# A change to a kernel

A Trainium2 kernel in Tile for eight cores. Each change is traced through the code before it is run; then its result is given, and at the end why.

## The inputs

From the reference program:

~~~python
D_MODEL = 1024
BATCH = 1
SEQ = 1024
DEPTH = 1
D_CONV = D_MODEL
CONV_K = 3
HEAD_DIM = 64
N_HEADS = 16
N_KV_HEADS = 4
GROUP = N_HEADS // N_KV_HEADS
D_ATTN = N_HEADS * HEAD_DIM
D_KV = N_KV_HEADS * HEAD_DIM
WINDOW = 128
BLOCK = 128
ROT_DIM = HEAD_DIM // 4
ROPE_THETA = 500000.0
ATTN_SCALE = 1.0 / math.sqrt(HEAD_DIM)
NEG_INF = -1e30
D_FF = ((8 * D_MODEL // 3 + 255) // 256) * 256
EPS = 1e-5
IN_WIDTHS = (D_CONV, D_CONV, D_CONV, D_ATTN, D_KV, D_KV, D_MODEL, D_MODEL)
N_IN = sum(IN_WIDTHS)
SPLIT_POINTS = tuple(int(v) for v in np.cumsum(IN_WIDTHS)[:-1])
kernel_name = "hybrid_gated_conv_swa_sink_block"
_drawn_inputs = setup_float32
def setup_float32(seed: int = 0) -> dict:
    key = jax.random.key(0)
    ks = jax.random.split(key, 13)
    f32 = jnp.float32
    def w(k, shape, fan_in):
        return jax.random.normal(k, shape, f32) * (fan_in ** -0.5)
    def gain(k, shape):
        return 1.0 + 0.05 * jax.random.normal(k, shape, f32)
    return {
        "x": jax.random.normal(ks[0], (BATCH, SEQ, D_MODEL), f32),
        "g_mix": gain(ks[1], (DEPTH, D_MODEL)),
        "w_in": w(ks[2], (DEPTH, D_MODEL, N_IN), D_MODEL),
        "conv_w": w(ks[3], (DEPTH, CONV_K, D_CONV), CONV_K),
        "attn_sinks": 0.5 * jax.random.normal(ks[4], (DEPTH, N_HEADS), f32),
        "w_conv_out": w(ks[5], (DEPTH, D_CONV, D_MODEL), D_CONV),
        "w_attn_out": w(ks[6], (DEPTH, D_ATTN, D_MODEL), D_ATTN),
        "w_o": w(ks[7], (DEPTH, D_MODEL, D_MODEL), D_MODEL),
        "g_ffn": gain(ks[8], (DEPTH, D_MODEL)),
        "w_gate_up": w(ks[9], (DEPTH, D_MODEL, 2 * D_FF), D_MODEL),
        "w_down": w(ks[10], (DEPTH, D_FF, D_MODEL), D_FF),
        "g_final": gain(ks[11], (D_MODEL,)),
    }
def setup_float32(seed=0):
    import zlib
    import numpy as np
    out = dict(_drawn_inputs(seed))
    spreads = {}
    factors = {'attn_sinks': 8.0}
    for name, (base, spread) in spreads.items():
        noise = np.random.default_rng([zlib.crc32(name.encode()), seed]).standard_normal(out[name].shape)
        drawn = base * np.exp(spread * noise) if base else spread * noise
        out[name] = __import__('jax').numpy.asarray(drawn.astype(out[name].dtype))
    for name, factor in factors.items():
        out[name] = (out[name] * factor).astype(out[name].dtype)
    return out
def setup_inputs():
    return {k: jnp.asarray(v).astype(jnp.bfloat16) for k, v in setup_float32(0).items()}
~~~

## The kernel

This version passes the check below.

~~~python
import math
import numpy as np
import ml_dtypes
from concourse import mybir, bass
from concourse.libnrt import (
    PhysicalAddress,
    get_dma_mask_from_physical,
    logical_to_physical_core_id,
)
AF = mybir.ActivationFunctionType
ALU = mybir.AluOpType
BF = mybir.dt.bfloat16
F32 = mybir.dt.float32
EPS = 1e-5
DFF = 2816
HF = DFF // 2
NT = HF // 128
def input_shard_spec():
    return {}
def _tables():
    cst0 = np.zeros((128, 384), np.float32)
    cst0[:, 256:384] = np.roll(np.eye(128), 64, axis=1)
    cst0[:, 0:128] = np.eye(128)
    for b in (0, 64):
        for i in range(8):
            cst0[b + 8 + i, 128 + b + i] = -1.0
            cst0[b + i, 128 + b + 8 + i] = 1.0
    cst1 = np.zeros((8, 128, 1288), np.float32)
    inv = 500000.0 ** (-np.arange(0, 16, 2, dtype=np.float32) / 16)
    q = np.arange(128)[:, None]
    j = np.arange(256)[None, :]
    rel = q + 128 - j
    ok = (rel >= 0) & (rel < 128)
    for c in range(8):
        g = c // 2
        pos = np.arange(384, dtype=np.float32) + (256 * g - 128)
        pos = np.maximum(pos, 0)
        ang = pos[None, :] * inv[:, None]
        cst1[c, :, 0:384] = 1.0
        for b in (0, 64):
            cst1[c, b : b + 8, 0:384] = np.cos(ang)
            cst1[c, b + 8 : b + 16, 0:384] = np.cos(ang)
            cst1[c, b : b + 8, 384:768] = np.sin(ang)
            cst1[c, b + 8 : b + 16, 384:768] = np.sin(ang)
        okA = ok & ((j >= 128) | (g > 0))
        cst1[c, :, 768:1024] = np.where(okA, 0.0, -1e30)
        cst1[c, :, 1024:1280] = np.where(ok, 0.0, -1e30)
        cst1[c, :, 1280:1288] = 1.0 if g > 0 else 0.0
    bf = ml_dtypes.bfloat16
    return cst0.astype(bf), cst1.reshape(8 * 128, 1288).astype(bf)
def kernel(tc, ins, outs):
    nc = tc.nc
    out = outs[0]
    cst0_np, cst1_np = _tables()
    cst0_d = nc.inline_tensor(cst0_np, name="cst0_tab")
    cst1_d = nc.inline_tensor(cst1_np, name="cst1_tab")
    pid = nc.sync.partition_id()
    h = pid % 2
    row0 = (pid // 2) * 256
    SYNC = mybir.DependencyInfo(mybir.DependencyClass.Sync, mybir.DependencyReason.DATA)
    loads = []
    DEPTH = 4
    def load(dst, src):
        d = nc.sync.dma_start(out=dst, in_=src)
        if len(loads) >= DEPTH:
            tc.add_manual_dep(d.ins, loads[-DEPTH].ins.name, SYNC, reason="queue depth")
        loads.append(d)
        return d
    import contextlib
    with contextlib.ExitStack() as st:
        pool = st.enter_context(tc.sbuf_pool(name="sb", bufs=1))
        rot = st.enter_context(tc.sbuf_pool(name="rot", bufs=2))
        w8p = st.enter_context(tc.sbuf_pool(name="w8p", bufs=11))
        psp = st.enter_context(tc.tile_pool(name="ps", bufs=8, space=bass.MemoryType.PSUM))
        def ps(dtype=F32):
            n = 512 if dtype == F32 else 1024
            return psp.tile([128, n], dtype, name="pst", tag="ps")
        def sb(shape, dtype=BF, name=None):
            return pool.tile(shape, dtype, name=name)
        def w8(shape):
            return w8p.tile(shape, BF, name="w8", tag="w8")
        attF = sb([128, 8, 128], name="attF")
        cyF = sb([128, 8, 128], name="cyF")
        gcF = sb([128, 8, 128], name="gcF")
        gaF = sb([128, 8, 128], name="gaF")
        xp = sb([128, 8, 128], name="xp")
        rsp = sb([128, 128], F32, name="rsp")
        rz = sb([128, 1024], name="rz")
        outF = sb([128, 8, 1024], name="outF")
        nc.vector.memset(outF[:].rearrange("p a b -> p (a b)").bitcast(F32), 0.0)
        nhalf = sb([128, 128], F32, name="nhalf")
        nc.gpsimd.memset(nhalf[:], -0.5)
        cst0 = sb([128, 384], name="cst0")
        nc.scalar.dma_start(out=cst0[:], in_=cst0_d[:, :])
        ident = cst0[:, 0:128]
        perm = cst0[:, 128:256]
        swap = cst0[:, 256:384]
        vec = sb([28, 128], name="vec")
        nc.scalar.dma_start(out=vec[0:8, :], in_=ins["g_mix"][0].rearrange("(a b) -> a b", b=128))
        nc.scalar.dma_start(out=vec[8:16, :], in_=ins["g_ffn"][0].rearrange("(a b) -> a b", b=128))
        X = ins["x"][0]
        xA = sb([128, 1024], name="xA")
        xB = sb([128, 1024], name="xB")
        xH = sb([128, 1024], name="xH")
        load(xA[:], X[bass.ds(row0, 128), :])
        load(xB[:], X[bass.ds(row0 + 128, 128), :])
        for k in range(3):
            nc.sync.dma_start(
                out=vec[16 + 4 * k : 20 + 4 * k, :],
                in_=ins["conv_w"][0][k, bass.ds(h * 512, 512)].rearrange("(a b) -> a b", b=128),
            )
        W = ins["w_in"][0].rearrange("(k p) n -> p k n", p=128)
        def seg(name, off, size, pieces):
            t = w8([128, 8, size]) if size == 512 else sb([128, 8, size], name=name)
            w = size // pieces
            def go(i):
                load(t[:, :, i * w : (i + 1) * w], W[:, :, bass.ds(h * size + (off + i * w), w)])
            return t, go
        wq, go_q = seg("wq", 3072, 512, 1)
        wk, go_k = seg("wk", 4096, 128, 1)
        wv, go_v = seg("wv", 4352, 128, 1)
        wcx, go_cx = seg("wcx", 2048, 512, 2)
        wcc, go_cc = seg("wcc", 1024, 512, 2)
        wcb, go_cb = seg("wcb", 0, 512, 2)
        wgc, go_gc = seg("wgc", 4608, 512, 2)
        wga, go_ga = seg("wga", 5632, 512, 2)
        for k0 in (0, 4):
            load(wq[:, k0 : k0 + 4, :], W[:, k0 : k0 + 4, bass.ds(h * 512 + 3072, 512)])
        load(xH[:], X[bass.ds((row0 + 896) % 1024, 128), :])
        go_k(0)
        go_v(0)
        cst1 = sb([128, 1288], name="cst1")
        load(cst1[:], cst1_d[bass.ds(pid * 128, 128), :])
        sinkb = sb([128, 8], name="sinkb")
        nc.sync.dma_start(
            out=sinkb[:], in_=ins["attn_sinks"][0, bass.ds(h * 8, 8)].partition_broadcast(128)
        )
        for i in range(2):
            go_cx(i)
            go_cc(i)
            go_cb(i)
        for i in range(2):
            go_gc(i)
        for i in range(2):
            go_ga(i)
        def mid_w(name):
            src = ins[name][0].rearrange("(k p) n -> p k n", p=128)
            res = []
            for half in range(2):
                t = w8([128, 4, 1024])
                for e in range(2):
                    k0 = half * 4 + e * 2
                    load(t[:, 2 * e : 2 * e + 2, :], src[:, k0 : k0 + 2, :])
                res.append(t)
            return lambda k, lo, n: res[k // 4][:, k % 4, lo : lo + n]
        Wc = mid_w("w_conv_out")
        Wa = mid_w("w_attn_out")
        xO = sb([128, 1024], name="xO")
        load(xO[:], X[bass.ds(pid * 128, 128), :])
        Wo = mid_w("w_o")
        GU = ins["w_gate_up"][0].rearrange("(k p) n -> p k n", p=128)
        gus = [[], []]
        for c0, w in ((0, 512), (512, 512), (1024, 384)):
            ts = [w8([128, 8, w]) for _ in range(2)]
            for lo in range(0, w, 256):
                n = min(256, w - lo)
                for e in range(2):
                    load(ts[e][:, :, lo : lo + n], GU[:, :, bass.ds(h * HF + (e * DFF + c0 + lo), n)])
            for e in range(2):
                gus[e].append(ts[e])
        Wg = lambda k, i: gus[0][i // 4][:, k, (i % 4) * 128 : (i % 4) * 128 + 128]
        Wu = lambda k, i: gus[1][i // 4][:, k, (i % 4) * 128 : (i % 4) * 128 + 128]
        wd_s = ins["w_down"][0]
        wds = []
        for i0, n in ((0, 4), (4, 4), (8, 3)):
            t = w8([128, n, 1024])
            for e in range(0, n, 2):
                m = min(2, n - e)
                load(
                    t[:, e : e + m, :],
                    wd_s[bass.ds(h * HF + (i0 + e) * 128, m * 128), :].rearrange("(k p) n -> p k n", p=128),
                )
            wds.append(t)
        Wd = lambda i, c: wds[i // 4][:, i % 4, c * 512 : (c + 1) * 512]
        gfin = sb([128, 1024], name="gfin")
        load(gfin[:], ins["g_final"][:].partition_broadcast(128))
        pt = ps(BF)
        nc.tensor.transpose(pt[:, 0:28], vec[:, :], ident[0:28, 0:28])
        gv = sb([128, 28], F32, name="gv")
        nc.vector.tensor_copy(gv[:], pt[:, 0:28])
        hT = sb([128, 8, 384], name="hT")
        for n, (xt, col) in enumerate(((xA, 128), (xB, 256), (xH, 0))):
            ms = sb([128, 1], F32, name=f"ms{n}")
            junk = rot.tile([128, 1024], BF, name="junk", bufs=1)
            if n == 1:
                nc.vector.tensor_tensor_reduce(
                    out=junk[:], in0=xt[:], in1=xt[:], scale=1.0 / 1024, scalar=0.0,
                    op0=ALU.mult, op1=ALU.add, accum_out=ms[:],
                )
            else:
                nc.scalar.activation(junk[:], xt[:], AF.Square, scale=1.0 / 32, accum_out=ms[:])
            rs = sb([128, 1], F32, name=f"rs{n}")
            nc.gpsimd.tensor_scalar(ms[:], ms[:], EPS, None, op0=ALU.add)
            nc.gpsimd.tensor_tensor(rs[:], ms[:], nhalf[:, 0:1], op=ALU.pow)
            dg = sb([128, 128], name=f"dg{n}")
            nc.vector.tensor_scalar(dg[:], ident, rs[:], None, op0=ALU.mult)
            for hf in range(2):
                p = ps()
                pv = p[:].rearrange("p (a b) -> p a b", b=128)
                for kk in range(4):
                    k = hf * 4 + kk
                    nc.tensor.matmul(
                        pv[:, kk, :], lhsT=xt[:, k * 128 : (k + 1) * 128], rhs=dg[:],
                        start=True, stop=True,
                    )
                if hf == 0:
                    nc.vector.tensor_tensor(
                        hT[:, 0:4, col : col + 128], pv,
                        gv[:, 0:4].unsqueeze(2).to_broadcast([128, 4, 128]), op=ALU.mult,
                    )
                else:
                    for kk in range(4):
                        nc.scalar.mul(hT[:, 4 + kk, col : col + 128], pv[:, kk, :], gv[:, 4 + kk : 5 + kk])
        qr = sb([128, 4, 256], name="qr")
        kr = sb([128, 384], name="kr")
        vb = sb([128, 3, 128], name="vb")
        C = cst1[:, 0:384]
        S = cst1[:, 384:768]
        def rope(dst, src, lo, n):
            p2 = ps()
            nc.tensor.matmul(p2[:, 0:n], lhsT=perm, rhs=src, start=True, stop=True)
            t2 = rot.tile([128, 384], BF, name="ropet")
            nc.vector.tensor_tensor(t2[:, 0:n], p2[:, 0:n], S[:, lo : lo + n], op=ALU.mult)
            nc.vector.tensor_tensor(dst, src, C[:, lo : lo + n], op=ALU.mult)
            nc.vector.tensor_tensor(dst, dst, t2[:, 0:n], op=ALU.add)
        for j in range(4):
            p = ps()
            for k in range(8):
                nc.tensor.matmul(
                    p[:, 0:256],
                    lhsT=wq[:, k, j * 128 : (j + 1) * 128],
                    rhs=hT[:, k, 128:384], start=(k == 0), stop=(k == 7),
                )
            qb = rot.tile([128, 256], BF, name="qb")
            nc.scalar.copy(qb[:], p[:, 0:256])
            rope(qr[:, j, :], qb[:], 128, 256)
        p = ps()
        for k in range(8):
            nc.tensor.matmul(p[:, 0:384], lhsT=wk[:, k, :], rhs=hT[:, k, :], start=(k == 0), stop=(k == 7))
        kb = sb([128, 384], name="kb")
        nc.scalar.mul(kb[:], p[:, 0:384], 0.125)
        rope(kr[:], kb[:], 0, 384)
        ks = sb([128, 384], name="ks")
        p = ps()
        nc.tensor.matmul(p[:, 0:384], lhsT=swap, rhs=kr[:], start=True, stop=True)
        nc.scalar.copy(ks[:], p[:, 0:384])
        p = ps()
        for r in range(3):
            for k in range(8):
                nc.tensor.matmul(
                    p[:, r * 128 : (r + 1) * 128], lhsT=hT[:, k, r * 128 : (r + 1) * 128],
                    rhs=wv[:, k, :], start=(k == 0), stop=(k == 7),
                )
        nc.scalar.mul(vb[:].rearrange("p a b -> p (a b)"), p[:, 0:384], 0.5)
        sinkf = sb([128, 8], F32, name="sinkf")
        nc.vector.tensor_copy(sinkf[:], sinkb[:])
        flag = sb([128, 1], F32, name="flag")
        nc.vector.tensor_copy(flag[:], cst1[:, 1280:1281])
        att = sb([128, 2, 4, 128], name="att")
        cy = sb([128, 2, 4, 128], name="cy")
        gcs = sb([128, 2, 4, 128], name="gcs")
        gas = sb([128, 2, 4, 128], name="gas")
        def attn_scores(j):
            mx = rot.tile([128, 4], F32, name="mx", bufs=4)
            res = []
            for e in range(2):
                p = ps()
                lo = 64 * e
                for b in range(2):
                    nc.tensor.matmul(
                        p[:, b * 256 : (b + 1) * 256],
                        lhsT=qr[lo : lo + 64, j, b * 128 : (b + 1) * 128],
                        rhs=(kr if e == j // 2 else ks)[lo : lo + 64, b * 128 : b * 128 + 256],
                        start=True, stop=True,
                    )
                tt = rot.tile([128, 2, 256], F32, name="tt", bufs=3)
                sk = sinkf[:, 2 * j + e : 2 * j + e + 1]
                for b in range(2):
                    nc.vector.tensor_tensor_reduce(
                        out=tt[:, b, :], in0=p[:, b * 256 : (b + 1) * 256],
                        in1=cst1[:, 768 + 256 * b : 1024 + 256 * b], scale=1.0, scalar=sk,
                        op0=ALU.add, op1=ALU.max, accum_out=mx[:, 2 * e + b : 2 * e + b + 1],
                    )
                res.append(tt)
            ngm = rot.tile([128, 4], F32, name="ngm", bufs=4)
            nc.vector.tensor_scalar(ngm[:], mx[:], -1.0, None, op0=ALU.mult)
            es = rot.tile([128, 4], F32, name="es", bufs=4)
            nc.vector.tensor_tensor(
                es[:].rearrange("p (e b) -> p e b", e=2),
                ngm[:].rearrange("p (e b) -> p e b", e=2),
                sinkf[:, 2 * j : 2 * j + 2].unsqueeze(2).to_broadcast([128, 2, 2]),
                op=ALU.add,
            )
            pr = rot.tile([128, 4, 256], BF, name="pr", bufs=3)
            sm = rot.tile([128, 4], F32, name="sm", bufs=4)
            for e in range(2):
                for b in range(2):
                    i = 2 * e + b
                    nc.scalar.activation(
                        pr[:, i, :], res[e][:, b, :], AF.Exp, bias=ngm[:, i : i + 1], scale=1.0,
                        accum_out=sm[:, i : i + 1],
                    )
            nc.scalar.activation(es[:], es[:], AF.Exp)
            nc.vector.tensor_tensor(sm[:], sm[:], es[:], op=ALU.add)
            nc.vector.reciprocal(sm[:], sm[:])
            for i in range(4):
                nc.vector.tensor_scalar(pr[:, i, :], pr[:, i, :], sm[:, i : i + 1], None, op0=ALU.mult)
            return pr
        def attn_out(j, pr):
            p = ps(BF)
            for i in range(4):
                for kb_ in range(2):
                    n = 2 * i + kb_
                    nc.tensor.transpose(
                        p[:, n * 128 : (n + 1) * 128], pr[:, i, kb_ * 128 : (kb_ + 1) * 128], ident
                    )
            pT = rot.tile([128, 8, 128], BF, name="pT")
            nc.vector.tensor_copy(pT[:].rearrange("p a b -> p (a b)"), p[:])
            o = ps()
            for e in range(2):
                lo = 64 * e
                for b in range(2):
                    for kb_ in range(2):
                        nc.tensor.matmul(
                            o[lo : lo + 64, b * 128 : (b + 1) * 128],
                            lhsT=vb[:, b + kb_, 64 * (j // 2) : 64 * (j // 2) + 64],
                            rhs=pT[:, 4 * e + 2 * b + kb_, :],
                            start=(kb_ == 0), stop=(kb_ == 1),
                        )
            nc.scalar.copy(att[:, :, j, :], o[:, 0:256].rearrange("p (b r) -> p b r", b=2))
        def conv(t):
            cs = slice(t * 128, (t + 1) * 128)
            pcx, pcc, pcb = ps(), ps(), ps()
            for w, p, lo in ((wcx, pcx, 126), (wcc, pcc, 126), (wcb, pcb, 128)):
                for k in range(8):
                    nc.tensor.matmul(
                        p[:, 0 : 384 - lo], lhsT=w[:, k, cs], rhs=hT[:, k, lo:384],
                        start=(k == 0), stop=(k == 7),
                    )
            cxs = rot.tile([128, 258], BF, name="cxs")
            nc.scalar.copy(cxs[:], pcx[:, 0:258])
            u = rot.tile([128, 258], BF, name="u")
            nc.vector.tensor_tensor(u[:], pcc[:, 0:258], cxs[:], op=ALU.mult)
            nc.vector.tensor_scalar(u[:, 0:2], u[:, 0:2], flag[:], None, op0=ALU.mult)
            y = rot.tile([128, 256], BF, name="y")
            wc = lambda i: gv[:, 16 + 4 * i + t : 17 + 4 * i + t]
            nc.vector.tensor_scalar(y[:], u[:, 0:256], wc(0), None, op0=ALU.mult)
            nc.vector.scalar_tensor_tensor(y[:], in0=u[:, 1:257], scalar=wc(1), in1=y[:], op0=ALU.mult, op1=ALU.add)
            nc.vector.scalar_tensor_tensor(y[:], in0=u[:, 2:258], scalar=wc(2), in1=y[:], op0=ALU.mult, op1=ALU.add)
            nc.vector.scalar_tensor_tensor(
                cy[:, :, t, :], in0=pcb[:, 0:256].rearrange("p (b r) -> p b r", b=2), scalar=0.5,
                in1=y[:].rearrange("p (b r) -> p b r", b=2), op0=ALU.mult, op1=ALU.mult,
            )
        def gates(w, dst):
            for t in (0, 2):
                p = ps()
                for e in range(2):
                    for k in range(8):
                        nc.tensor.matmul(
                            p[:, e * 256 : (e + 1) * 256], lhsT=w[:, k, (t + e) * 128 : (t + e + 1) * 128],
                            rhs=hT[:, k, 128:384], start=(k == 0), stop=(k == 7),
                        )
                nc.scalar.activation(
                    dst[:, :, t : t + 2, :], p[:].rearrange("p (t b r) -> p b t r", t=2, b=2), AF.Tanh, scale=0.5
                )
        G8 = [list(range(8))]
        shared = [attF[:], cyF[:], gcF[:], gaF[:], xp[:], rsp[:], rz[:], outF[:]]
        with tc.collective(replica_groups=G8, shared_outs=shared, sems=8) as cc:
            def arms():
                for arm in tc.SwitchCoreId([mybir.EngineType.Pool], n=128):
                    ph = int(arm) % 128
                    yield ph, ph % 2, PhysicalAddress.from_phys(ph), PhysicalAddress.from_phys(ph ^ 1)
            def spread(src, dst, sem):
                for ph, hh, me, peer in arms():
                    for b, to in ((1 - hh, peer), (hh, me)):
                        cc.remote_dma(
                            dst[:, 4 * hh : 4 * hh + 4, :].rearrange("p a b -> p (a b)"),
                            src[:, b].rearrange("p a b -> p (a b)"),
                            remote_sem=cc.sems[sem], pid=to.pnc, routing_id=to.rid, dma_engine_mask=0xFFFF,
                        )
                cc.wait_inc(cc.sems[sem], 32, acquire=[dst[:]])
            def to_peer(src, dst, sem):
                for ph, hh, me, peer in arms():
                    cc.remote_dma(
                        dst, src, remote_sem=cc.sems[sem], pid=peer.pnc, routing_id=peer.rid, dma_engine_mask=0xFFFF
                    )
                cc.wait_inc(cc.sems[sem], 16, acquire=[dst])
            prs = []
            for j in range(4):
                prs.append(attn_scores(j))
                conv(j)
                attn_out(j, prs[j])
            spread(att, attF, 0)
            spread(cy, cyF, 1)
            gates(wgc, gcs)
            spread(gcs, gcF, 2)
            gates(wga, gas)
            spread(gas, gaF, 3)
            mg = [sb([128, 4, 128], name=f"mg{b}") for b in range(2)]
            def proj(w, src):
                res = []
                for b in range(2):
                    p = ps()
                    for oo in range(4):
                        o = b * 4 + oo
                        for k in range(8):
                            nc.tensor.matmul(
                                p[:, oo * 128 : (oo + 1) * 128], lhsT=w(k, o * 128, 128),
                                rhs=src[:, k, :], start=(k == 0), stop=(k == 7),
                            )
                    res.append(p)
                return res
            pc = proj(Wc, cyF)
            m1 = []
            for b in range(2):
                m = sb([128, 512], name=f"m1{b}")
                nc.vector.scalar_tensor_tensor(
                    m[:], in0=gcF[:, 4 * b : 4 * b + 4, :].rearrange("p a b -> p (a b)"), scalar=1.0,
                    in1=pc[b][:], op0=ALU.add, op1=ALU.mult,
                )
                m1.append(m)
            pa = proj(Wa, attF)
            for b in range(2):
                m2 = rot.tile([128, 512], BF, name="m2")
                nc.vector.scalar_tensor_tensor(
                    m2[:], in0=gaF[:, 4 * b : 4 * b + 4, :].rearrange("p a b -> p (a b)"), scalar=1.0,
                    in1=pa[b][:], op0=ALU.add, op1=ALU.mult,
                )
                nc.vector.tensor_tensor(
                    mg[b][:].rearrange("p a b -> p (a b)"), m1[b][:], m2[:], op=ALU.add
                )
            px = [ps(), ps()]
            for half in range(2):
                for b in range(2):
                    for oo in range(4):
                        o = b * 4 + oo
                        reg = px[b][:, oo * 128 : (oo + 1) * 128]
                        if half == 0:
                            nc.tensor.matmul(
                                reg, lhsT=xO[:, o * 128 : (o + 1) * 128], rhs=ident, start=(oo == 0), stop=False,
                            )
                        for kk in range(4):
                            nc.tensor.matmul(
                                reg, lhsT=Wo(half * 4 + kk, o * 128, 128), rhs=mg[half][:, kk, :],
                                start=False, stop=(half == 1 and oo == 3 and kk == 3),
                            )
            xo = sb([128, 8, 128], name="xo")
            x2T = sb([128, 8, 128], name="x2T")
            sq = sb([128, 8, 128], name="sq")
            for b in range(2):
                for e in range(2):
                    o = b * 4 + e * 2
                    src = px[b][:, e * 256 : (e + 1) * 256].rearrange("p (a b) -> p a b", a=2)
                    nc.vector.tensor_tensor(
                        xo[:, o : o + 2, :], src,
                        gv[:, 8 + o : 10 + o].unsqueeze(2).to_broadcast([128, 2, 128]), op=ALU.mult,
                    )
                nc.scalar.activation(
                    sq[:, b * 4 : b * 4 + 4, :].rearrange("p a b -> p (a b)"), px[b][:], AF.Square, scale=1.0 / 32
                )
            to_peer(xo[:].rearrange("p a b -> p (a b)"), xp[:].rearrange("p a b -> p (a b)"), 4)
            for b in range(2):
                nc.scalar.copy(x2T[:, b * 4 : b * 4 + 4, :].rearrange("p a b -> p (a b)"), px[b][:])
            ones = sb([128, 128], name="ones")
            nc.vector.memset(ones[:], 1.0)
            rsB = sb([128, 256], F32, name="rsB")
            rso = sb([128, 128], F32, name="rso")
            def stats():
                p = ps()
                for k in range(8):
                    nc.tensor.matmul(p[:, 0:128], lhsT=ones[:], rhs=sq[:, k, :], start=(k == 0), stop=(k == 7))
                nc.vector.tensor_scalar(rso[:], p[:, 0:128], EPS, None, op0=ALU.add)
                nc.gpsimd.tensor_tensor(rso[:], rso[:], nhalf[:], op=ALU.pow)
                to_peer(rso[:], rsp[:], 5)
                nc.vector.tensor_copy(rsB[:, 0:128], rso[:])
                nc.vector.tensor_copy(rsB[:, 128:256], rsp[:])
            aT = []
            def ffn_mm(i, p, rhs, col):
                for e, w in enumerate((Wg, Wu)):
                    for k in range(8):
                        nc.tensor.matmul(
                            p[:, e * 256 + col : e * 256 + col + 128], lhsT=w(k, i),
                            rhs=rhs[:, k, :], start=(k == 0), stop=(k == 7),
                        )
            def ffn_act(i, p):
                t = rot.tile([128, 2, 256], BF, name="fft", bufs=3)
                nc.vector.tensor_tensor(
                    t[:], p[:].rearrange("p (e r) -> p e r", e=2),
                    rsB[:].unsqueeze(1).to_broadcast([128, 2, 256]), op=ALU.mult,
                )
                s = rot.tile([128, 256], BF, name="ffs", bufs=3)
                nc.scalar.activation(s[:], t[:, 0, :], AF.Silu)
                a = sb([128, 256], name=f"aT{i}")
                nc.vector.tensor_tensor(a[:], s[:], t[:, 1, :], op=ALU.mult)
                aT.append(a)
            AHEAD = 3
            pf = []
            for i in range(AHEAD):
                p = ps()
                pf.append(p)
                ffn_mm(i, p, xo, 0)
                if i == 0:
                    stats()
            for i in range(AHEAD):
                ffn_mm(i, pf[i], xp, 128)
                ffn_act(i, pf[i])
            for i in range(AHEAD, NT):
                p = ps()
                ffn_mm(i, p, xo, 0)
                ffn_mm(i, p, xp, 128)
                ffn_act(i, p)
            pz = sb([128, 1024], name="pz")
            pp = [ps(), ps()]
            for i in range(NT):
                for c in range(2):
                    nc.tensor.matmul(
                        pp[c][:], lhsT=aT[i][:, 128:256], rhs=Wd(i, c),
                        start=(i == 0), stop=(i == NT - 1),
                    )
            nc.vector.tensor_copy(pz[:, 0:512], pp[0][:])
            nc.scalar.copy(pz[:, 512:1024], pp[1][:])
            to_peer(pz[:], rz[:], 6)
            po = [ps(), ps()]
            yb = sb([128, 1024], name="yb")
            sst = sb([128, 2], F32, name="sst")
            for c in range(2):
                for i in range(NT):
                    nc.tensor.matmul(
                        po[c][:], lhsT=aT[i][:, 0:128], rhs=Wd(i, c),
                        start=(i == 0), stop=False,
                    )
                for oo in range(4):
                    nc.tensor.matmul(
                        po[c][:, oo * 128 : (oo + 1) * 128], lhsT=x2T[:, c * 4 + oo, :], rhs=ident,
                        start=False, stop=False,
                    )
                nc.tensor.matmul(po[c][:], lhsT=ident, rhs=rz[:, c * 512 : (c + 1) * 512], start=False, stop=True)
                junk = rot.tile([128, 512], BF, name="junk2", bufs=1)
                nc.scalar.activation(junk[:], po[c][:], AF.Square, scale=1.0 / 32, accum_out=sst[:, c : c + 1])
            rsf = sb([128, 1], F32, name="rsf")
            nc.vector.tensor_tensor(rsf[:], sst[:, 0:1], sst[:, 1:2], op=ALU.add)
            nc.gpsimd.tensor_scalar(rsf[:], rsf[:], EPS, None, op0=ALU.add)
            nc.gpsimd.tensor_tensor(rsf[:], rsf[:], nhalf[:, 0:1], op=ALU.pow)
            for c in range(2):
                cs = slice(c * 512, (c + 1) * 512)
                nc.vector.scalar_tensor_tensor(
                    yb[:, cs], in0=po[c][:], scalar=rsf[:], in1=gfin[:, cs], op0=ALU.mult, op1=ALU.mult
                )
            for arm in tc.SwitchCoreId([mybir.EngineType.Pool], n=256):
                lg = arm.logical
                r = lg % 8
                me = arm.pa.phys
                dst = logical_to_physical_core_id(lg - r, arm.node_id_4, trn_type="TRN2")
                mask = get_dma_mask_from_physical(me, dst)
                to = PhysicalAddress.from_phys(dst)
                cc.remote_dma(
                    outF[:, r, :], yb[:], remote_sem=cc.sems[7], pid=to.pnc, routing_id=to.rid, dma_engine_mask=mask
                )
                if r == 0:
                    tot = sum(
                        bin(get_dma_mask_from_physical(
                            logical_to_physical_core_id(lg + s, arm.node_id_4, trn_type="TRN2"), dst)).count("1")
                        for s in range(8)
                    )
                    cc.wait_inc(cc.sems[7], tot, acquire=[outF[:]])
            nc.sync.dma_start(out=out[0].rearrange("(r p) n -> p r n", p=128), in_=outF[:])
~~~

## The check

Each version is built for the chip and then run in the instruction-level simulator with its race detector on. The run must end, and the outputs must be finite and agree with the reference within bounds. A version can fail by a data race, a semaphore race, a deadlock, NaN or inf, wrong values, a read of memory that it has not written, or a refusal by the build. The simulator fills memory that was never written with NaN and refuses most reads of bytes that still belong to an earlier tile. Tile gives a tile its slot at its first write; tiles of one tag take their slots in the order in which the code first writes them, while other ready work may be reordered; a deadlock over slots is found when the kernel is built.

## Change 1, to the kernel above

~~~diff
--- before.py
+++ after.py
@@ -87,7 +87,17 @@
         rsp = sb([128, 128], F32, name="rsp")
         rz = sb([128, 1024], name="rz")
         outF = sb([128, 8, 1024], name="outF")
-        nc.vector.memset(outF[:].rearrange("p a b -> p (a b)").bitcast(F32), 0.0)
+        ones = sb([128, 8], name="ones")
+        nc.gpsimd.memset(ones[:], 1.0)
+        onesf = sb([128, 128], F32, name="onesf")
+        nc.gpsimd.memset(onesf[:], 1.0)
+        zz = sb([128, 512], name="zz")
+        nc.vector.memset(zz[:], 0.0)
+        za = sb([128, 1], F32, name="za")
+        nc.scalar.activation(za[:], zz[:, 0:1], AF.Exp)
+        pw = ps()
+        for _ in range(8):
+            nc.tensor.matmul(pw[:], lhsT=zz[:, 0:128], rhs=zz[:], start=True, stop=True)
         nhalf = sb([128, 128], F32, name="nhalf")
         nc.gpsimd.memset(nhalf[:], -0.5)
         cst0 = sb([128, 384], name="cst0")
@@ -95,9 +105,12 @@
         ident = cst0[:, 0:128]
         perm = cst0[:, 128:256]
         swap = cst0[:, 256:384]
-        vec = sb([28, 128], name="vec")
+        vec = sb([16, 128], name="vec")
+        vecc = sb([12, 128], name="vecc")
         nc.scalar.dma_start(out=vec[0:8, :], in_=ins["g_mix"][0].rearrange("(a b) -> a b", b=128))
         nc.scalar.dma_start(out=vec[8:16, :], in_=ins["g_ffn"][0].rearrange("(a b) -> a b", b=128))
+        gfin = sb([128, 1024], name="gfin")
+        nc.scalar.dma_start(out=gfin[:], in_=ins["g_final"][:].partition_broadcast(128))
         X = ins["x"][0]
         xA = sb([128, 1024], name="xA")
         xB = sb([128, 1024], name="xB")
@@ -106,7 +119,7 @@
         load(xB[:], X[bass.ds(row0 + 128, 128), :])
         for k in range(3):
             nc.sync.dma_start(
-                out=vec[16 + 4 * k : 20 + 4 * k, :],
+                out=vecc[4 * k : 4 + 4 * k, :],
                 in_=ins["conv_w"][0][k, bass.ds(h * 512, 512)].rearrange("(a b) -> a b", b=128),
             )
         W = ins["w_in"][0].rearrange("(k p) n -> p k n", p=128)
@@ -182,14 +195,13 @@
                 )
             wds.append(t)
         Wd = lambda i, c: wds[i // 4][:, i % 4, c * 512 : (c + 1) * 512]
-        gfin = sb([128, 1024], name="gfin")
-        load(gfin[:], ins["g_final"][:].partition_broadcast(128))
         pt = ps(BF)
-        nc.tensor.transpose(pt[:, 0:28], vec[:, :], ident[0:28, 0:28])
-        gv = sb([128, 28], F32, name="gv")
-        nc.vector.tensor_copy(gv[:], pt[:, 0:28])
+        nc.tensor.transpose(pt[:, 0:16], vec[:, :], ident[0:16, 0:16])
+        gv = sb([128, 16], F32, name="gv")
+        nc.vector.tensor_copy(gv[:], pt[:, 0:16])
         hT = sb([128, 8, 384], name="hT")
-        for n, (xt, col) in enumerate(((xA, 128), (xB, 256), (xH, 0))):
+        rstd = {}
+        def rms(n, xt):
             ms = sb([128, 1], F32, name=f"ms{n}")
             junk = rot.tile([128, 1024], BF, name="junk", bufs=1)
             if n == 1:
@@ -204,6 +216,9 @@
             nc.gpsimd.tensor_tensor(rs[:], ms[:], nhalf[:, 0:1], op=ALU.pow)
             dg = sb([128, 128], name=f"dg{n}")
             nc.vector.tensor_scalar(dg[:], ident, rs[:], None, op0=ALU.mult)
+            rstd[n] = dg
+        def turn(n, xt, col):
+            dg = rstd[n]
             for hf in range(2):
                 p = ps()
                 pv = p[:].rearrange("p (a b) -> p a b", b=128)
@@ -221,6 +236,10 @@
                 else:
                     for kk in range(4):
                         nc.scalar.mul(hT[:, 4 + kk, col : col + 128], pv[:, kk, :], gv[:, 4 + kk : 5 + kk])
+        rms(0, xA)
+        rms(1, xB)
+        turn(0, xA, 128)
+        turn(1, xB, 256)
         qr = sb([128, 4, 256], name="qr")
         kr = sb([128, 384], name="kr")
         vb = sb([128, 3, 128], name="vb")
@@ -233,6 +252,7 @@
             nc.vector.tensor_tensor(t2[:, 0:n], p2[:, 0:n], S[:, lo : lo + n], op=ALU.mult)
             nc.vector.tensor_tensor(dst, src, C[:, lo : lo + n], op=ALU.mult)
             nc.vector.tensor_tensor(dst, dst, t2[:, 0:n], op=ALU.add)
+        qbs = []
         for j in range(4):
             p = ps()
             for k in range(8):
@@ -241,19 +261,18 @@
                     lhsT=wq[:, k, j * 128 : (j + 1) * 128],
                     rhs=hT[:, k, 128:384], start=(k == 0), stop=(k == 7),
                 )
-            qb = rot.tile([128, 256], BF, name="qb")
+            qb = sb([128, 256], name=f"qb{j}")
             nc.scalar.copy(qb[:], p[:, 0:256])
-            rope(qr[:, j, :], qb[:], 128, 256)
+            qbs.append(qb)
+            if j == 0:
+                rms(2, xH)
+            if j == 2:
+                turn(2, xH, 0)
         p = ps()
         for k in range(8):
             nc.tensor.matmul(p[:, 0:384], lhsT=wk[:, k, :], rhs=hT[:, k, :], start=(k == 0), stop=(k == 7))
         kb = sb([128, 384], name="kb")
         nc.scalar.mul(kb[:], p[:, 0:384], 0.125)
-        rope(kr[:], kb[:], 0, 384)
-        ks = sb([128, 384], name="ks")
-        p = ps()
-        nc.tensor.matmul(p[:, 0:384], lhsT=swap, rhs=kr[:], start=True, stop=True)
-        nc.scalar.copy(ks[:], p[:, 0:384])
         p = ps()
         for r in range(3):
             for k in range(8):
@@ -262,6 +281,17 @@
                     rhs=wv[:, k, :], start=(k == 0), stop=(k == 7),
                 )
         nc.scalar.mul(vb[:].rearrange("p a b -> p (a b)"), p[:, 0:384], 0.5)
+        rope(kr[:], kb[:], 0, 384)
+        for j in range(4):
+            rope(qr[:, j, :], qbs[j][:], 128, 256)
+        pt = ps(BF)
+        nc.tensor.transpose(pt[:, 0:12], vecc[:, :], ident[0:12, 0:12])
+        cvw = sb([128, 12], F32, name="cvw")
+        nc.vector.tensor_copy(cvw[:], pt[:, 0:12])
+        ks = sb([128, 384], name="ks")
+        p = ps()
+        nc.tensor.matmul(p[:, 0:384], lhsT=swap, rhs=kr[:], start=True, stop=True)
+        nc.scalar.copy(ks[:], p[:, 0:384])
         sinkf = sb([128, 8], F32, name="sinkf")
         nc.vector.tensor_copy(sinkf[:], sinkb[:])
         flag = sb([128, 1], F32, name="flag")
@@ -316,7 +346,7 @@
             for i in range(4):
                 nc.vector.tensor_scalar(pr[:, i, :], pr[:, i, :], sm[:, i : i + 1], None, op0=ALU.mult)
             return pr
-        def attn_out(j, pr):
+        def attn_turn(pr):
             p = ps(BF)
             for i in range(4):
                 for kb_ in range(2):
@@ -326,6 +356,8 @@
                     )
             pT = rot.tile([128, 8, 128], BF, name="pT")
             nc.vector.tensor_copy(pT[:].rearrange("p a b -> p (a b)"), p[:])
+            return pT
+        def attn_out(j, pT):
             o = ps()
             for e in range(2):
                 lo = 64 * e
@@ -353,7 +385,7 @@
             nc.vector.tensor_tensor(u[:], pcc[:, 0:258], cxs[:], op=ALU.mult)
             nc.vector.tensor_scalar(u[:, 0:2], u[:, 0:2], flag[:], None, op0=ALU.mult)
             y = rot.tile([128, 256], BF, name="y")
-            wc = lambda i: gv[:, 16 + 4 * i + t : 17 + 4 * i + t]
+            wc = lambda i: cvw[:, 4 * i + t : 1 + 4 * i + t]
             nc.vector.tensor_scalar(y[:], u[:, 0:256], wc(0), None, op0=ALU.mult)
             nc.vector.scalar_tensor_tensor(y[:], in0=u[:, 1:257], scalar=wc(1), in1=y[:], op0=ALU.mult, op1=ALU.add)
             nc.vector.scalar_tensor_tensor(y[:], in0=u[:, 2:258], scalar=wc(2), in1=y[:], op0=ALU.mult, op1=ALU.add)
@@ -361,8 +393,8 @@
                 cy[:, :, t, :], in0=pcb[:, 0:256].rearrange("p (b r) -> p b r", b=2), scalar=0.5,
                 in1=y[:].rearrange("p (b r) -> p b r", b=2), op0=ALU.mult, op1=ALU.mult,
             )
-        def gates(w, dst):
-            for t in (0, 2):
+        def gates(w, dst, t):
+            if True:
                 p = ps()
                 for e in range(2):
                     for k in range(8):
@@ -395,17 +427,31 @@
                         dst, src, remote_sem=cc.sems[sem], pid=peer.pnc, routing_id=peer.rid, dma_engine_mask=0xFFFF
                     )
                 cc.wait_inc(cc.sems[sem], 16, acquire=[dst])
-            prs = []
-            for j in range(4):
-                prs.append(attn_scores(j))
-                conv(j)
-                attn_out(j, prs[j])
+            S0 = attn_scores(0)
+            conv(0)
+            S1 = attn_scores(1)
+            conv(1)
+            T0 = attn_turn(S0)
+            S2 = attn_scores(2)
+            conv(2)
+            attn_out(0, T0)
+            T1 = attn_turn(S1)
+            S3 = attn_scores(3)
+            conv(3)
+            attn_out(1, T1)
+            T2 = attn_turn(S2)
+            spread(cy, cyF, 1)
+            gates(wgc, gcs, 0)
+            attn_out(2, T2)
+            T3 = attn_turn(S3)
+            gates(wgc, gcs, 2)
+            attn_out(3, T3)
             spread(att, attF, 0)
-            spread(cy, cyF, 1)
-            gates(wgc, gcs)
             spread(gcs, gcF, 2)
-            gates(wga, gas)
+            gates(wga, gas, 0)
+            gates(wga, gas, 2)
             spread(gas, gaF, 3)
+            nc.scalar.activation(za[:], zz[:, 0:1], AF.Silu)
             mg = [sb([128, 4, 128], name=f"mg{b}") for b in range(2)]
             def proj(w, src):
                 res = []
@@ -471,16 +517,21 @@
             to_peer(xo[:].rearrange("p a b -> p (a b)"), xp[:].rearrange("p a b -> p (a b)"), 4)
             for b in range(2):
                 nc.scalar.copy(x2T[:, b * 4 : b * 4 + 4, :].rearrange("p a b -> p (a b)"), px[b][:])
-            ones = sb([128, 128], name="ones")
-            nc.vector.memset(ones[:], 1.0)
             rsB = sb([128, 256], F32, name="rsB")
             rso = sb([128, 128], F32, name="rso")
+            rc = sb([128, 1], F32, name="rc")
+            dgo = sb([128, 128], F32, name="dgo")
             def stats():
                 p = ps()
                 for k in range(8):
-                    nc.tensor.matmul(p[:, 0:128], lhsT=ones[:], rhs=sq[:, k, :], start=(k == 0), stop=(k == 7))
-                nc.vector.tensor_scalar(rso[:], p[:, 0:128], EPS, None, op0=ALU.add)
-                nc.gpsimd.tensor_tensor(rso[:], rso[:], nhalf[:], op=ALU.pow)
+                    nc.tensor.matmul(p[:, 0:1], lhsT=sq[:, k, :], rhs=ones[:, 0:1], start=(k == 0), stop=(k == 7))
+                nc.vector.tensor_scalar(rc[:], p[:, 0:1], EPS, None, op0=ALU.add)
+                nc.gpsimd.tensor_tensor(rc[:], rc[:], nhalf[:, 0:1], op=ALU.pow)
+                nc.vector.tensor_scalar(dgo[:], ident, rc[:], None, op0=ALU.mult)
+            def stats2():
+                p = ps()
+                nc.tensor.matmul(p[:, 0:128], lhsT=onesf[:], rhs=dgo[:], start=True, stop=True)
+                nc.vector.tensor_copy(rso[:], p[:, 0:128])
                 to_peer(rso[:], rsp[:], 5)
                 nc.vector.tensor_copy(rsB[:, 0:128], rso[:])
                 nc.vector.tensor_copy(rsB[:, 128:256], rsp[:])
@@ -511,6 +562,8 @@
                 ffn_mm(i, p, xo, 0)
                 if i == 0:
                     stats()
+                if i == 1:
+                    stats2()
             for i in range(AHEAD):
                 ffn_mm(i, pf[i], xp, 128)
                 ffn_act(i, pf[i])
@@ -573,4 +626,5 @@
                         for s in range(8)
                     )
                     cc.wait_inc(cc.sems[7], tot, acquire=[outF[:]])
-            nc.sync.dma_start(out=out[0].rearrange("(r p) n -> p r n", p=128), in_=outF[:])
+            with tc.If(pid == 0):
+                nc.sync.dma_start(out=out[0].rearrange("(r p) n -> p r n", p=128), in_=outF[:])
~~~

### Trace

1. Hunks in the diff's order.
   - The `outF` memset goes. `ones` [128,8], `onesf` [128,128] F32, `zz` [128,512], `za` [128,1] and a PSUM tile `pw` with eight matmuls arrive.
   - `vec` shrinks to 16 rows, and `vecc` [12,128] takes the conv rows. `gfin` moves to the ACT queue.
   - `gv` becomes 16 wide. The norm loop is split into `rms` and `turn`.
   - `qb` leaves `rot` (two slots) for four named tiles in `pool`. The ropes move later and `cvw` is new.
   - `attn_out` splits into `attn_turn` and `attn_out`, `gates` takes one `t`, and the head order is rewritten.
   - `stats` splits in two, with new `rc` and `dgo` F32.
   - The final store is put under `tc.If(pid == 0)`.

2. Does anything read `outF` unwritten? On core 0 each sender writes `outF[:, r, :]` for r = 0..7, and `cc.wait_inc(cc.sems[7], tot, acquire=[outF[:]])` precedes the read. On cores 1..7 nothing writes it locally, and the only read is now inside the If. The old memset served exactly those cores. How `pid == 0` is lowered is not printed. The other shared buffers `attF` and `rz` never had a memset, so `outF` needs none to be a remote target.

3. Warm-up: `nc.vector.memset(zz[:], 0.0)` fills all 512 columns before the Exp and the matmuls read them. Each matmul writes 512 fp32 columns, which is one bank, with start and stop set. `pw` has no reader, and its bank frees after the eighth matmul. `za` has no reader either, and its second write by Silu is on the same engine.

4. Are the small vectors intact? The `vec` rows 0:8 and 8:16 are both loaded and transposed with `ident[0:16, 0:16]` into `pt[:, 0:16]`. `gv[:, 8 + o : 10 + o]` tops out at o = 6, so 14:16, inside 16. The `vecc` rows are 0:4, 4:8 and 8:12. `cvw[:, 4*i + t]` runs from 0 to 11, where the old index was 16 higher. Both bf16 transposes have even counts, 16 and 12, starting at column 0, so the pairwise word write lands properly.

5. Norm split: `rms(0)`, `rms(1)`, `turn(0)`, `turn(1)` fill `hT` columns 128:384, all that the q matmuls read. `rms(2)` comes at j = 0 and `turn(2)` at j = 2, filling columns 0:128 before the `wk` matmuls read `hT[:, k, :]`. `rstd[2]` exists by then. The k and v matmuls use only `hT`, and `rope(kr[:])` now precedes the `swap` matmul that reads `kr`. `qr` is filled for j = 0..3 before `attn_scores(0)`.

6. Rotating slots in the new head order. `pr` has 3: S0, S1, S2, then S3 takes the slot of S0, whose reader `attn_turn(S0)` is written earlier. `pT` has 2: T2 takes T0's slot after `attn_out(0, T0)`, and T3 takes T1's after `attn_out(1, T1)`. `tt` has 3 with two per call, each read by its own Exp. `mx`, `ngm`, `es` and `sm` have 4 for four calls. None of these slots waits on a later-written reader.

7. Semaphores: `spread(cy, cyF, 1)` follows `conv(3)`, so all four `cy` slices exist. `spread(att, attF, 0)` follows `attn_out(3, T3)`. `gates(wgc, gcs, 0)` and `gates(wgc, gcs, 2)` precede the spread on 2. Increments still come as two DMAs of 16 against a wait of 32, one index per use.

8. Statistics: `lhsT=sq[:, k, :], rhs=ones[:, 0:1]` gives rows on partitions, summed over eight k. `rc` is that plus EPS to the power -0.5, copied out of PSUM by VectorE, so GpSimd touches only SBUF. `dgo` is the diagonal. `onesf.T @ dgo` gives value rc[n] in column n of every partition, which is the old `rso`. Both matmul operands are F32. PSUM there holds three `pf` tiles and at most two statistics tiles, besides `px` until it is evacuated, at most seven of eight.

9. Space: is there room for the additions? Growth is a few KiB, so the total has to be formed, padded to 32 bytes per partition. `pool` after the change:
   - `attF`, `cyF`, `gcF`, `gaF`, `xp` 10240; `rsp` 512; `rz` 2048; `outF` 16384: 29184.
   - `ones` 32, `onesf` 512, `zz` 1024, `za` 32, `nhalf` 512, `cst0` 768, `vec` 256, `vecc` 256, `gfin` 2048: 34624.
   - `xA`, `xB`, `xH` 6144; `wk`, `wv` 4096; `cst1` 2592; `sinkb` 32; `xO` 2048; `gv` 64; `hT` 6144: 55744.
   - `ms`/`rs` 192, `dg` 768, `qr` 2048, `kr` 768, `vb` 768, four `qb` 2048, `kb` 768, `cvw` 64, `ks` 768, `sinkf` and `flag` 64: 64000.
   - `att`, `cy`, `gcs`, `gas` 8192; `mg` 2048; `m1` 2048; `xo`, `x2T`, `sq` 6144; `rsB` 1024; `rso` 512; `rc` 32; `dgo` 512; eleven `aT` 5632; `pz`, `yb` 4096; `sst`, `rsf` 64: 94304.

10. `rot`: `junk` 2048, `ropet` 1536, the four small tags 512, `tt` 6144, `pr` 6144, `pT` 4096, `cxs` 1088, `u` 1088, `y` 1024, `m2` 2048, `fft` 3072, `ffs` 1536, `junk2` 1024: 31360. `w8p`: 11 × 8192 = 90112. The sum is 94304 + 31360 + 90112 = 215776.

11. The limit: the Trainium skill's SBUF page gives 224 KiB active less 16 KiB of descriptor scratch, about 208 KiB, or 212992 bytes. The passing kernel was smaller by 4480 (`onesf`, `zz`, `za`, `vecc`, `qb0..3`, `cvw`, `rc`, `dgo`) and larger by 1312 (`ones` 224, `gv` 64, `rot` `qb` 1024), so it took 212608. That fits with 384 bytes over. The new version is 3168 larger and exceeds 212992 by 2784. Every name in `pool` is its own tag with one slot, and nothing in the diff lowers the `w8p` count, so no printed line gives the bytes back. The page says "about", which leaves a little doubt on the exact bound.

12. Weighing: the data flow, slots, semaphores and statistics close. The store under the If depends on lowering that is not printed. The fault met first would be at allocation: 215776 bytes per partition against 212992, certain on every schedule if the bound is exact. The forecast is a refusal by the build for lack of SBUF space.

Verdict before the run: the build refuses it (chance of passing: 27 in 100).

### Result

The version was refused by the build.

~~~text
ValueError: Not enough space for pool "w8p" with 88 kb per partition, max_allocated=0 in MemoryType.SB. There was 85.125 kb per partition left
Pool allocated at kernel.py:87
~~~

## Trying a fix

Steps 9 to 11 found this fault. Pool "w8p" needs 88 KiB, the 11 slots of 8192 bytes in step 10, while 85.125 KiB was left, so 2.875 KiB, or 2944 bytes, is missing. Two buffers of 2048 bytes can live in `xA` and `xB`, dead after the norm.

~~~diff
--- before.py
+++ after.py
@@ -573,5 +573,5 @@
                 ffn_mm(i, p, xp, 128)
                 ffn_act(i, p)
-            pz = sb([128, 1024], name="pz")
+            pz = xA
             pp = [ps(), ps()]
             for i in range(NT):
@@ -585,5 +585,5 @@
             to_peer(pz[:], rz[:], 6)
             po = [ps(), ps()]
-            yb = sb([128, 1024], name="yb")
+            yb = xB
             sst = sb([128, 2], F32, name="sst")
             for c in range(2):
~~~

Dropping the tiles `pz` and `yb` frees 4096 bytes, which leaves 89.125 KiB for a pool of 88 KiB. `xA` and `xB` have the same shape and dtype, and their last reads are in `rms` and `turn`, long before the down projection; Tile orders the new writes after those reads. The new reuse adds little risk. The main doubt is what the refusal hid: the store under `tc.If(pid == 0)`, whose lowering is not printed, and `outF` without its memset. Chance of passing: 72 in 100.

The patched version passed the check.

The run confirms that 4096 freed bytes cover the missing 2944, leaving 1152 spare. It also answers the forecast's doubt about the If and the missing memset, in the simulator only, as the patched version was not run on a chip. The patch cures the fault and gives up no part of the change; the new writes only follow long-finished reads. The 2048 bytes of `qb0` to `qb3` could likely share `gas`, untested.

## Why change 1 failed

The rule is that all SBUF pools open at the same time must together fit one partition's budget. It comes from the message, and the Trainium skill's SBUF page, with about 208 KiB usable, agrees to within 160 bytes of the recounted pools.

Before the change the same eleven slots of `w8p` were protected by a margin of about 224 bytes: the net growth of 3168 less the shortage of 2944.

On a chip. The build refuses this version, so no program exists and nothing reaches a chip.

The trace in hindsight. The forecast was right, through the byte sum of steps 9 to 11. The totals 94304, 31360 and 90112 recount correctly.

Step 11's "384 bytes over" for the passing kernel is false under the builder's bound: 3168 less 2944 leaves 224. Its "by 2784" is the overshoot against 212992; the message makes it 2944. The 160 bytes between are not explained by printed lines.

Step 5's "use only `hT`" is false: those matmuls also read `wk` and `wv`.

Step 2 inferred from `attF` and `rz` that `outF` needs no memset. It and step 12 left the lowering of `tc.If(pid == 0)` open. The patched version keeps the If and has no memset of `outF`, so its passing run settles both doubts, in the simulator only.

To carry over. When a change adds named tiles to a kernel whose pools nearly fill SBUF, sum the padded bytes of every tile and slot against about 208 KiB, and set each addition against the tiles removed, since a spare of a few hundred bytes is spent at once.
